# A change to a kernel

A Trainium2 kernel in raw Bass. Each change is traced through the code before it is run; then its result is given, and at the end why.

## The inputs

From the reference program:

~~~python
D_MODEL = 2048
BATCH = 1
SEQ = 256
DEPTH = 2
CHUNK = 64
N_MIXERS = 2
N_FOX = (DEPTH + 1) // 2
N_RWKV = DEPTH // 2
FOX_HEADS = 16
FOX_HEAD_DIM = D_MODEL // FOX_HEADS
Q_BLOCK = 128
RWKV_HEAD_DIM = 64
RWKV_HEADS = D_MODEL // RWKV_HEAD_DIM
DECAY_LORA = 96
AAA_LORA = 96
GATE_LORA = 256
D_FF = 5632
CONV_WIDTH = 3
NORM_EPS = 1e-6
GN_EPS = 64e-5
kernel_name = "hybrid_fox_rwkv7_convffn_adaln"
_drawn_inputs = setup_inputs
def setup_inputs(seed: int = 0) -> dict:
    key = jax.random.key(seed)
    ks = jax.random.split(key, 32)
    D, F, H, N = D_MODEL, D_FF, FOX_HEADS, RWKV_HEAD_DIM
    nrm = lambda k, shape, s: jax.random.normal(k, shape, jnp.float32) * s
    return {
        "x": nrm(ks[0], (BATCH, SEQ, D), 1.0),
        "c": nrm(ks[1], (BATCH, D), 1.0),
        "mod_w": nrm(ks[2], (DEPTH, D, 6 * D), 0.5 * D ** -0.5),
        "mod_b": nrm(ks[3], (DEPTH, 6 * D), 0.01),
        "norm_g": 1.0 + nrm(ks[4], (DEPTH, 4, D), 0.05),
        "fox_w_in": nrm(ks[5], (N_FOX, D, 3 * D + H), D ** -0.5),
        "fox_b_f": jax.random.uniform(ks[6], (N_FOX, H), jnp.float32, 1.0, 5.0),
        "fox_w_out": nrm(ks[7], (N_FOX, D, D), D ** -0.5),
        "rwkv_mu": jax.random.uniform(ks[8], (N_RWKV, 6, D), jnp.float32),
        "rwkv_w0": jax.random.uniform(ks[9], (N_RWKV, D), jnp.float32, -6.0, -1.0),
        "rwkv_w1": nrm(ks[10], (N_RWKV, D, DECAY_LORA), D ** -0.5),
        "rwkv_w2": nrm(ks[11], (N_RWKV, DECAY_LORA, D), 0.1 * DECAY_LORA ** -0.5),
        "rwkv_a0": nrm(ks[12], (N_RWKV, D), 0.1),
        "rwkv_a1": nrm(ks[13], (N_RWKV, D, AAA_LORA), D ** -0.5),
        "rwkv_a2": nrm(ks[14], (N_RWKV, AAA_LORA, D), 0.1 * AAA_LORA ** -0.5),
        "rwkv_g1": nrm(ks[15], (N_RWKV, D, GATE_LORA), D ** -0.5),
        "rwkv_g2": nrm(ks[16], (N_RWKV, GATE_LORA, D), GATE_LORA ** -0.5),
        "rwkv_k_k": 0.85 + nrm(ks[17], (N_RWKV, D), 0.05),
        "rwkv_k_a": 1.0 + nrm(ks[18], (N_RWKV, D), 0.05),
        "rwkv_r_k": nrm(ks[19], (N_RWKV, RWKV_HEADS, N), 0.1),
        "rwkv_w_r": nrm(ks[20], (N_RWKV, D, D), D ** -0.5),
        "rwkv_w_k": nrm(ks[21], (N_RWKV, D, D), D ** -0.5),
        "rwkv_w_v": nrm(ks[22], (N_RWKV, D, D), D ** -0.5),
        "rwkv_w_o": nrm(ks[23], (N_RWKV, D, D), D ** -0.5),
        "rwkv_gn_w": 1.0 + nrm(ks[24], (N_RWKV, D), 0.05),
        "rwkv_gn_b": nrm(ks[25], (N_RWKV, D), 0.01),
        "ffn_w_in": nrm(ks[26], (DEPTH, D, 2 * F), D ** -0.5),
        "ffn_conv_w": nrm(ks[27], (DEPTH, CONV_WIDTH, 2 * F), CONV_WIDTH ** -0.5),
        "ffn_conv_b": nrm(ks[28], (DEPTH, 2 * F), 0.01),
        "ffn_w_out": nrm(ks[29], (DEPTH, F, D), F ** -0.5),
    }
def setup_inputs(seed=0):
    import zlib
    import numpy as np
    out = dict(_drawn_inputs(seed))
    spreads = {}
    factors = {'rwkv_w1': 8.0,
     'rwkv_w2': 8.0,
     'rwkv_a0': 4.289,
     'rwkv_a1': 4.235,
     'rwkv_a2': 4.248,
     'rwkv_gn_w': 4.083,
     'rwkv_gn_b': 8.0,
     'ffn_conv_b': 8.0}
    for name, (base, spread) in spreads.items():
        noise = np.random.default_rng([zlib.crc32(name.encode()), seed]).standard_normal(out[name].shape)
        drawn = base * np.exp(spread * noise) if base else spread * noise
        out[name] = __import__('jax').numpy.asarray(drawn.astype(out[name].dtype))
    for name, factor in factors.items():
        out[name] = (out[name] * factor).astype(out[name].dtype)
    return out
~~~

## The kernel

This version passes the check below. Parts that the changes do not touch are left out, as marked.

~~~python
import math
from contextlib import ExitStack
import numpy as np
import concourse.bass as bass
from concourse import mybir
F32 = mybir.dt.float32
F32R = mybir.dt.float32r
I32 = mybir.dt.int32
ALU = mybir.AluOpType
ACT = mybir.ActivationFunctionType
AX_X = mybir.AxisListType.X
ds = bass.ds
P = 128
D = 2048
S = 256
FF = 5632
KT = D // P
FT = FF // P
TT = S // P
SLAB = 256
NSLAB = D // SLAB
HEADS = 16
LORA = 96
HD = 64
CH = S // HD
# ... lines 26 to 35 left out
C_CONVW = 544
C_CONVB = C_CONVW + 6 * 2 * FT
C_ALL = C_CONVB + 2 * 2 * FT
MODT = 96
# ... lines 40 to 116 left out
class Steps:
# ... lines 118 to 120 left out
    def inc(self, name):
        n = self.next - len(self.first)
        due = self.first[self.next] if n < 0 else self.names[n % len(self.names)]
        assert due == name, (due, name)
        self.next += 1
        return self.sem, 1
    def at(self, name, i=0):
        if name in self.first:
            return self.sem, self.first.index(name) + 1
        return self.sem, i * len(self.names) + (len(self.first) + self.names.index(name) + 1)
    def ended(self, i):
        assert self.first
        return self.sem, i * len(self.names) + len(self.first)
def at_start(i, n):
    return isinstance(i, int) and i == 0 and n <= 0
# ... lines 136 to 142 left out
def trunk(nc, a, out):
# ... lines 144 to 154 left out
    ph_chunk = Phase(8, "m" * KT, gemv=2)
# ... lines 156 to 161 left out
    with ctx:
# ... lines 163 to 167 left out
        O_XS = O_X + 4 * KT * S
        O_RAW = O_XS + 8 * KT * S
        O_HI = O_RAW + NR * 4096
        O_LO = O_HI + NH * 4096
        O_ACT = O_LO + NH * 4096
        O_SMALL = O_ACT + 8 * FT * S
        def at(name, offset, shape, dt=F32):
            n = 4
            for s in shape[1:]:
                n *= s
            return nc.alloc_sbuf_tensor_at(name, shape, dt, offset=offset), offset + n
# ... lines 179 to 204 left out
        rs = take(small, "rs", [P, S])
# ... lines 206 to 243 left out
        rk, _ = at("rk", O_ACT, [P, KT, 2, S])
        O_V = O_ACT + 8 * KT * S
        O_HB = O_V + 8 * KT * S
        vfm, _ = at("vfm", O_V, [P, KT, S])
# ... lines 248 to 252 left out
        ta = take(r, "ta", [LORA, S])
# ... lines 254 to 257 left out
        r1 = [O_XS, O_RAW]
        r2 = [O_HI, O_ACT]
        r3 = [O_V + 4 * KT * S, o_hb_end]
        U = [P, 2, S]
        sig = take(r1, "sig", [P, 2, 2, S])
        dec = take(r1, "dec", U)
        kkr = take(r1, "kkr", U)
        sqk = take(r1, "sqk", U)
        tmpa = take(r1, "tmpa", U)
        kp = take(r1, "kp", U)
        pinv = take(r1, "pinv", U)
        bneg = take(r1, "bneg", U)
        zsb = take(r1, "zsb", [P, 2, CH, HD])
        lnm = take(r1, "lnm", [P, 2, CH, HD])
        pcum = take(r1, "pcum", [P, 2, CH, HD + 1])
        csum = take(r1, "csum", [P, 2 * CH * HD])
        keep = take(r1, "keep", [P, 2 * CH * HD])
        khat, vloc = pinv, tmpa
# ... lines 276 to 278 left out
        gate = [take(r2, f"gate{q}", U) for q in range(2)]
        bonv = [take(r2, f"bonv{q}", U) for q in range(2)]
# ... lines 281 to 284 left out
        lw = take(r3, "lw", [P, 4, SLAB])
        yc = take(r3, "yc", U)
        sqy = take(r3, "sqy", U)
        ysb = take(r3, "ysb", U)
        pend = [take(small, f"pend{q}", [P, 2, CH]) for q in range(2)]
# ... lines 290 to 292 left out
        nr8 = take(r1, "nr8", [P, 8])
        sd8 = take(r1, "sd8", [P, 8])
        nrb = take(small, "nrb", [P, 8, HD])
        sdb = take(r3, "sdb", [P, 8, HD])
# ... lines 297 to 301 left out
        ps = [duo[b // 2][:, b % 2, :] for b in range(4)]
# ... lines 303 to 306 left out
        eps = [con[:, K_EPS:K_EPS + 1], con[:, K_EPS + 1:K_EPS + 2]]
# ... lines 308 to 318 left out
        def steps(name, names, first=""):
            return Steps(sem(name), names, first)
# ... lines 321 to 339 left out
        at_a = steps("at_a", "e00 e01 e10 e11 hi0 hi1")
        up = [dict(a1=steps(f"up{n}_a1", "t0 t1 g"), a2=steps(f"up{n}_a2", "t0 t1 hi"),
                   s1=steps(f"up{n}_s1", "side"), s2=steps(f"up{n}_s2", "side"),
                   u1=steps(f"up{n}_u1", "u"), u2=steps(f"up{n}_u2", "u"),
                   v1=steps(f"up{n}_v1", "p0 p1 c0 c1"), v2=steps(f"up{n}_v2", "p0 p1 c0 c1 prod lo"),
                   z=steps(f"up{n}_z", "zero")) for n in range(2)]
        lo_a = steps("lo_a", "tw ta tg")
        mix_zero = steps("mix_zero", "zero")
# ... lines 348 to 357 stand in the diff
        pr_v = steps("pr_v", "ub0 arb0 lk0 ub1 arb1 lk1 ln tb "
                     + " ".join(f"u{n}p{p}" for n in range(1, LEVELS) for p in range(2)), "hka nka hw0 one keep cz cst pone")
        sc_pe = steps("sc_pe", " ".join(f"rhs{c} sa{c} m{c} y{c}" for c in range(CH - 1)) + f" rhs{CH - 1} sa{CH - 1} "
                      f"y{CH - 1} mean var vx")
        sc_a = steps("sc_a", " ".join(f"rhs{c} sa{c}" for c in range(CH)) + " y sqy sd hi")
        sc_v = steps("sc_v", "st0a st0b " + " ".join(f"sp{c}a sp{c}b st{c}a st{c}b" for c in range(1, CH - 1))
                     + " yc rd rs yn gn0 gn1 bo o lo", "first")
        fin_pe = steps("fin_pe", " ".join(f"x{n}" for n in range(8)))
# ... lines 366 to 377 left out
        def flat(t):
            return t[:, :, :].rearrange("p a s -> p (a s)")
# ... lines 380 to 402 left out
        def waited(engine):
            engine.nop(nofuse=True)
# ... lines 405 to 416 left out
        def _(sp):
# ... lines 418 to 480 left out
            sp.wait_ge(*norm[2]["a"].at("hi7"))
            sp.dma_start(lvl[:, :, :], a["consts"][:, K_LEVEL:K_LEVEL + LEVELS * P].rearrange(
                "p (l s) -> p l s", l=LEVELS)).then_inc(lvl_in, 16)
            def lora_second(i):
                sp.dma_start(lw[0:LORA, 0, :], a["rwkv_w2"][0][:, ds(i * SLAB, SLAB)]).then_inc(lw_in, 16)
                sp.dma_start(lw[0:LORA, 1, :], a["rwkv_a2"][0][:, ds(i * SLAB, SLAB)]).then_inc(lw_in, 16)
                sp.dma_start(lw[:, 2:4, :], a["rwkv_g2"][0].rearrange("(k p) n -> p k n", p=P)[
                    :, :, ds(i * SLAB, SLAB)]).then_inc(lw_in, 16)
            def gemv_pieces(i, ks):
                for k in ks:
                    slot = ph_chunk.raw(k)
                    if not at_start(i, k - NR + 1):
                        sp.wait_ge(gemv_used, i * (KT // 2) + ((k - NR) // 2 + 1))
                    u, kt = divmod(2 * k, KT)
                    sp.dma_start(slots[slot].rearrange("p (k n) -> p k n", k=2),
                                 mod_w[1][:, kt:kt + 2, ds(i * 1024 + (32 * P + u * 512), 512)]).then_inc(raw_in[slot], 16)
# ... lines 497 to 507 stand in the diff
            sp.wait_ge(gemv_used, ph_chunk.iters * KT // 2)
            out_pieces(ph_rwkv_out, w_o, 4)
            up_pieces(1)
            out_pieces(ph_down[1], w_down[1], DOWN_PIECES)
            for n in range(8):
                sp.wait_ge(*fin_a.at(f"x{n}"))
                cols = slice((n // 2) * 4 * P, (n // 2 + 1) * 4 * P)
                sp.dma_start(out[0].rearrange("(t p) d -> p t d", p=P)[:, n % 2, cols],
                             xout[:, n % 2, cols]).then_inc(out_done, 16)
            sp.wait_ge(out_done, 16 * 8)
        @block.gpsimd
        def _(pool):
            def sum_squares(n):
                o = outp[n]
                for s in range(NSLAB - 1):
                    pool.wait_ge(*o["a"].at("sq", s))
                    src = sq[:, 2 * s:2 * s + 2, :].rearrange("p t s -> p (t s)")
                    if s == 0:
                        pool.tensor_copy(sqsum[:, :], src).then_inc(*o["g"].inc("add"))
                    else:
                        pool.wait_ge(*o["g"].at("add", s - 1))
                        pool.tensor_tensor(sqsum[:, :], sqsum[:, :], src, ALU.add).then_inc(*o["g"].inc("add"))
            sum_squares(0)
            sum_squares(1)
            def products(i, q):
                t0, g_ = i * 2, hd_g
                if at_start(i, 0):
# ... lines 535 to 542 stand in the diff
                pool.tensor_copy(pcol[:, 3, :], col[:, ds(t0 + C_RK, 2)]).then_inc(*g_.inc("c3"))
                pool.tensor_copy(kkr[:, :, :], rk[:, ds(t0, 2), 1, :]).then_inc(*g_.inc("k"))
                pool.wait_ge(*g_.at("k", i))
                waited(pool)
                for p in range(2):
                    pool.tensor_scalar(kkr[:, p, :], kkr[:, p, :], pcol[:, 0, p:p + 1], None,
                                       ALU.mult).then_inc(*g_.inc(f"kk{p}"))
                pool.wait_ge(*g_.at("kk1", i))
                pool.tensor_tensor(sqk[:, :, :], kkr[:, :, :], kkr[:, :, :], ALU.mult).then_inc(*g_.inc("sqk"))
                for p in range(2):
                    pool.wait_ge(*hd_a.at(f"sa{p}", i))
                    waited(pool)
                    pool.tensor_scalar(tmpa[:, p, :], sig[:, 1, p, :], pcol[:, 1, p:p + 1], pcol[:, 2, p:p + 1],
                                       ALU.mult, ALU.add).then_inc(*g_.inc(f"t{p}"))
                pool.wait_ge(*g_.at("t1", i))
# ... lines 558 to 572 stand in the diff
            products(1, 1)
            with pool.Fori(1, ph_chunk.iters // 2) as i2:
                products(i2 * 2, 0)
                products(i2 * 2 + 1, 1)
# ... lines 577 to 579 left out
        def _(sc):
# ... lines 581 to 615 left out
            def out_proj(n, ph, per_slab, following=None):
                o = outp[n]
                def result(i, s):
                    slab = i * 4 + s
                    sc.wait_ge(w_used, ph.weight(i, (s + 1) * per_slab - 1))
                    src = ps[s][:, :].rearrange("p (m t) -> p m t", m=2)
# ... lines 622 to 671 left out
            def fox_q(i):
                sc.wait_ge(w_used, ph_fox.weight(i, 3))
                sc.activation(qf[:, :, :], ps[0][:, :].rearrange("p (m t) -> p m t", m=2), ACT.Copy,
                              scale=float(P) ** -0.5).then_inc(*fx_a.inc("q"))
# ... lines 676 to 722 left out
            def up_proj(n):
# ... lines 724 to 728 left out
                def taps(i, half, steps_):
                    sc.wait_ge(*s["u2" if half else "u1"].at("u", i))
                    for m in range(2):
                        c = i * 2 + (half * FT + m)
                        sc.activation(vb[:, 2 * half + m, :], ub[:, 2 * half + m, 2:S + 2], ACT.Identity,
                                      bias=col[:, ds(c + (C_CONVB + 2 * FT * n), 1)],
                                      scale=col[:, ds(c + (C_CONVW + 2 * FT * (3 * n + 2)), 1)]).then_inc(
# ... lines 736 to 832 left out
            def sigmoids(i):
                t0 = i * 2
                sc.wait_ge(*hd_pe.at("lora", i))
                for b, nm in enumerate(("sw", "sa")):
# ... lines 837 to 856 stand in the diff
                    if turn:
                        sc.wait_ge(*sc_pe.at(name, n_))
                        sc.activation((rhs_s if name[0] == "r" else sa)[:, :, :].rearrange("p a s -> p (a s)"),
                                      bank[:, 0:2 * HD], ACT.Copy).then_inc(*sc_a.inc(name))
                def tokens_out(name, dst, b):
                    if prep:
# ... lines 863 to 865 left out
                def z_out(n):
                    if prep:
                        for p in range(2):
                            sc.wait_ge(*pr_pe.at(f"z{n}p{p}", i))
                            sc.activation(zsb[:, p, :, :].rearrange("p c s -> p (c s)"), ps[p][:, 0:S],
                                          ACT.Copy).then_inc(*pr_a.inc(f"z{n}p{p}"))
                def gemv_result(u):
                    if prep:
                        sc.wait_ge(gemv_used, i * (KT // 2) + 4 * (u + 1))
                        sc.activation(mfin[:, 0:512], ps[7][:, :], ACT.Copy).then_inc(gemv_out, 1)
# ... lines 876 to 878 left out
                out("sa0", ps[5])
                tokens_out("k", ktok, 3)
                for c in range(1, CH):
                    out(f"rhs{c}", ps[4])
                    out(f"sa{c}", ps[5])
# ... lines 884 to 909 stand in the diff
            x_hi(3)
            up_proj(1)
            out_proj(3, ph_down[1], DOWN_PIECES)
            for n in range(8):
# ... lines 914 to 917 left out
        def _(v):
# ... lines 919 to 943 left out
            def adaln_out(ph, i, u=0):
                n = unit_cols[ph] // P
                t = i * (n * ph.units) + (unit_tile0[ph] + u * n)
                v.wait_ge(mod_summed, ph.unit(i, u))
                v.tensor_tensor(mod[:, ds(t, n)], pmod[:, 0:n], col[:, ds(t + C_MODB, n)], ALU.add).then_inc(mod_written, 1)
# ... lines 949 to 973 left out
            def x_norm(n):
                s = norm[n]
                layer, which = divmod(n, 2)
                scale = MODT * layer + 3 * KT * which + KT
# ... lines 978 to 1221 left out
            for j in range(3):
# ... lines 1223 to 1227 left out
                def rkv_body(i, first):
                    def both(what):
# ... lines 1230 to 1243 left out
            v.tensor_tensor(ncol[:, :], ncol[:, :], hka[:, :], ALU.add).then_inc(*pr_v.inc("nka"))
            v.tensor_scalar(hw0[:, :, :], col[:, C_W0:C_W0 + 2 * KT].rearrange("p (b t) -> p b t", b=2), 0.5, None,
                            ALU.mult).then_inc(*pr_v.inc("hw0"))
            v.memset(keep[:, :], 1.0).then_inc(*pr_v.inc("one"))
            v.wait_ge(*pr_v.at("one"))
            v.memset(keep[:, :].rearrange("p (c s) -> p c s", s=HD)[:, :, 0:1], 0.0).then_inc(*pr_v.inc("keep"))
            v.memset(cst[:, :, :], 0.0).then_inc(*pr_v.inc("cz"))
            v.wait_ge(*pr_v.at("cz"))
            v.tensor_copy(cst[:, :, 0], cact[:, :]).then_inc(*pr_v.inc("cst"))
            v.memset(pcum[:, :, :, 0:1], 1.0).then_inc(*pr_v.inc("pone"))
            v.nop().then_inc(*sc_v.inc("first"))
            def decays(i, q):
                c_ = hd_v
                if at_start(i, 0):
                    v.wait_ge(*pr_v.at("pone"))
                v.wait_ge(*hd_a.at("sw1", i))
                v.tensor_scalar(sig[:, 0, :, :], sig[:, 0, :, :], 0.5, 0.5, ALU.mult, ALU.add).then_inc(*c_.inc("sig"))
                v.wait_ge(*c_.at("sig", i))
                v.tensor_tensor_scan(csum[:, :], keep[:, :], sig[:, 0, :, :].rearrange("p a s -> p (a s)"), 0.0,
# ... lines 1263 to 1270 stand in the diff
                v.reciprocal(nr8[:, :], nr8[:, :]).then_inc(*c_.inc("nr"))
                v.wait_ge(*c_.at("nr", i))
# ... lines 1273 to 1280 stand in the diff
            def decay_r(i, q):
                c_, t0 = hd_v, i * 2
                for p in range(2):
                    last = v.tensor_tensor(rr[q][:, p, :, 1, :],
                                           rk[:, ds(t0 + p, 1), 0, :].rearrange("p a (c s) -> p (a c) s", s=HD),
                                           pcum[:, p, :, 1:HD + 1], ALU.mult)
                last.then_inc(*c_.inc("r1"))
            def bonus(i, q):
                v.wait_ge(*hd_pe.at("bon", i))
                v.tensor_tensor(bonv[q][:, :, :], ps[5][:, :].rearrange("p (m t) -> p m t", m=2),
                                vfm[:, ds(i * 2, 2), :], ALU.mult).then_inc(*hd_v.inc("bonv"))
            def b_k(i):
                c_ = hd_v
                v.wait_ge(*hd_g.at("t1", i))
                v.wait_ge(*c_.at("r1", i))
                v.scalar_tensor_tensor(bneg[:, :, :], sig[:, 1, :, :], 1.0, kkr[:, :, :], ALU.add, ALU.mult).then_inc(
                    *c_.inc("kka"))
                v.wait_ge(*c_.at("kka", i))
                v.wait_ge(*hd_a.at("pinv", i))
                v.scalar_tensor_tensor(flat(bneg), flat(bneg), -0.5, flat(pinv), ALU.mult, ALU.mult).then_inc(
                    *c_.inc("bneg"))
                v.wait_ge(*c_.at("bneg", i))
                v.wait_ge(*hd_g.at("kp", i))
                v.tensor_tensor(flat(khat), flat(kp), flat(pinv), ALU.mult).then_inc(*c_.inc("khat"))
            def chunk_head(i, q):
                decays(i, q)
# ... lines 1307 to 1312 stand in the diff
                def decayed(c):
                    if not turn:
                        return
                    v.wait_ge(*sc_v.at(f"st{c - 1}b", n_))
                    for p in range(2):
                        v.tensor_scalar(std[:, p, :], st[:, c % 2, p, :], pend[w][:, p, c:c + 1], None,
                                        ALU.mult).then_inc(*sc_v.inc(f"sp{c}" + "ab"[p]))
                def state(c):
                    if not turn:
                        return
                    if c:
                        v.wait_ge(*sc_v.at(f"sp{c}b", n_))
                    v.wait_ge(*sc_pe.at(f"m{c}", n_))
                    if c == 0:
                        for p in range(2):
                            v.tensor_scalar(st[:, 1, p, :], ps[4][:, P + p * HD:P + p * HD + HD],
                                            pend[w][:, p, 0:1], None, ALU.mult).then_inc(*sc_v.inc("st0" + "ab"[p]))
# ... lines 1330 to 1334 left out
                def masked(p):
                    if not prep:
                        return
                    bank = ps[p][:, :].rearrange("p (c u s) -> p c u s", c=CH, u=2)
# ... lines 1339 to 1344 left out
                    v.tensor_tensor(arb[q][:, p, :, :], bank[:, :, 1, :], mask(K_MBK + HD, CH), ALU.mult).then_inc(
                        *pr_v.inc(f"arb{p}"))
                    v.wait_ge(*pr_pe.at(f"pk{p}", i))
                    v.tensor_tensor(lka[q][:, p, :, :, :].rearrange("p c u s -> p c (u s)"),
                                    ps[2 + p][:, :].rearrange("p (c s) -> p c s", c=CH),
                                    con[:, K_MBK:K_MBK + P].unsqueeze(1).broadcast_to([P, CH, P]),
                                    ALU.mult).then_inc(*pr_v.inc(f"lk{p}"))
                def doubled(n, p):
                    if not prep:
                        return
                    v.wait_ge(*pr_pe.at(f"u{n}p{p}", i))
                    waited(v)
                    if n == LEVELS - 1:
                        v.copy_predicated(ut[q][:, p, :, 0, :], level(n, 0, CH),
                                          ps[2 + p][:, :].rearrange("p (c u s) -> p c u s", c=CH, u=2)[:, :, 0, :]
                                          ).then_inc(*pr_v.inc(f"u{n}p{p}"))
                    else:
                        v.copy_predicated(
# ... lines 1363 to 1370 stand in the diff
                state(1)
                decayed(2)
                masked(1)
                state(2)
                if prep:
                    v.wait_ge(*pr_pe.at("ln", i))
                    both = ps[0][:, :].rearrange("p (c s) -> p c s", s=HD)
                    v.tensor_tensor(lnm[:, :, :, :].rearrange("p a c s -> p (a c) s"), both, mask(K_ML, 2 * CH),
# ... lines 1379 to 1434 stand in the diff
            x_norm(3)
            up_proj(1)
            out_proj(3, ph_down[1])
        @block.tensor
        def _(pe):
            def slab(ph, i, w0_, n, bank, src, tokens=False, ready=None, only=None):
# ... lines 1441 to 1475 left out
            def adaln_sum(ph, i, u=0):
                if ph is ph_chunk:
                    pe.wait_ge(gemv_out, 2 * i + (u + 1))
                else:
                    pe.wait_ge(raw_done, ph.done(i, ph.m_at[u * KT + KT - 1]))
                if not at_start(i, ph.unit0 + u):
                    pe.wait_ge(mod_written, ph.unit(i, u - 1))
                n = unit_cols[ph] // P
                for t in range(n):
                    last = pe.matmul(pmod[:, t:t + 1], mfin[:, t * P:t * P + P], ones[:, 0:1], start=True, stop=True,
                                     skip_group_check=True)
                last.then_inc(mod_summed, 1)
# ... lines 1488 to 1606 left out
            for j, (w0_, nw_) in enumerate(((0, 2), (2, 2))):
                for q in range(nw_):
# ... lines 1609 to 1611 left out
                    for k in range(8):
                        kt = 8 * q + k
                        for h, (w_, s_) in enumerate(((whi, 0), (whi, 1), (wlo, 0))):
                            wk = w_[:, ph_lora.half(w), :, :].rearrange("p k n -> p (k n)")[:, k * LORA:(k + 1) * LORA]
                            last = pe.matmul(ps[4 + j][0:LORA, 0:S], wk, mix_to(j)[:, kt, s_, :], start=kt == 0 and h == 0,
# ... lines 1617 to 1619 left out
            for j in range(3):
                with pe.Fori(0, 4) as i:
                    paired_slab(ph_rkv[j], i, 0, 0, mix_to(3 + j), ready=lambda r_: mix_lo.at("lo", 8 * (3 + j) + r_))
                    paired_slab(ph_rkv[j], i, 4, 2, mix_to(3 + j))
# ... lines 1624 to 1649 stand in the diff
                    for t in range(TT):
                        last = small_mm(bank[:, p * S + t * P:p * S + t * P + P],
                                        src[:, 4 * p + 2 * t:4 * p + 2 * t + 2, :].rearrange("p a s -> p (a s)"), ident)
                last.then_inc(*name)
            def gemv(i, u, b):
                if b == 0 and not at_start(i, ph_chunk.unit0 + u):
                    pe.wait_ge(mod_written, ph_chunk.unit(i, u - 1))
                for k in (8 * u + 2 * b, 8 * u + 2 * b + 1):
                    pe.wait_ge(raw_in[ph_chunk.raw(k)], ph_chunk.landed(i, k))
                waited(pe)
                for k in (8 * u + 2 * b, 8 * u + 2 * b + 1):
                    for e in range(2):
                        kt = (2 * k + e) % KT
                        g = kt % 4
                        last = pe.matmul(ps[7][32 * g:32 * g + 32, :], cst[:, kt, :],
                                         slots[ph_chunk.raw(k)][:, 512 * e:512 * e + 512], start=b == 0, stop=b == 3,
# ... lines 1666 to 1684 stand in the diff
            def chunk_lap(i, q, prep=True, turn=True, ahead=True):
                c_, n_, w = pr_pe, i - 1, 1 - q
                def turned(name, bank, src, *ready):
                    for r_ in ready:
                        pe.wait_ge(*r_)
                    waited(pe)
# ... lines 1691 to 1695 left out
                    last_.then_inc(*c_.inc(name))
                def by_kk_r(name, bank, src, p, *ready):
                    for r_ in ready:
                        pe.wait_ge(*r_)
                    waited(pe)
# ... lines 1701 to 1748 left out
                def z_mm(n):
                    if not prep:
                        return
                    for p in range(2):
                        pe.wait_ge(*(pr_v.at("tb", i) if n == 1 else pr_v.at(f"u{n - 1}p{p}", i)))
                        waited(pe)
                        for c in range(CH):
                            for h in heads:
                                last_ = small_mm(ps[p][h, c * HD:(c + 1) * HD], lnm[h, p, c, :],
                                                 ut[q][h, p, c, 0, :])
                        last_.then_inc(*c_.inc(f"z{n}p{p}"))
                def u_mm(n):
                    if not prep:
                        return
                    for p in range(2):
                        pe.wait_ge(*pr_a.at(f"z{n}p{p}", i))
                        waited(pe)
                        for c in range(CH):
                            for h in heads:
                                last_ = small_mm(ps[2 + p][h, c * P:c * P + HD], ut[q][h, p, c, 1, :], zsb[h, p, c, :])
                                if n < LEVELS - 1:
                                    last_ = small_mm(ps[2 + p][h, c * P + HD:(c + 1) * P], zsb[h, p, c, :],
# ... lines 1771 to 1784 stand in the diff
                    turned("ktok", ps[3], khat, hd_v.at("khat", i))
                state_y(0)
                rhs(1)
                if prep:
                    by_kk_r("pb0", ps[0], bneg, 0)
                solve(1)
                if prep:
                    by_kk_r("pk0", ps[2], khat, 0, pr_a.at("bt", i))
# ... lines 1793 to 1803 left out
                if prep:
                    pe.wait_ge(*pr_v.at("arb0", i))
                    waited(pe)
                    for p in range(2):
                        for c in range(CH):
                            for h in heads:
                                last = small_mm(ps[0][h, (p * CH + c) * HD:(p * CH + c + 1) * HD],
                                                rr[q][h, p, c, 0, :], bneg[h, p, c * HD:(c + 1) * HD])
                    last.then_inc(*c_.inc("ln"))
                solve(3)
# ... lines 1814 to 1861 stand in the diff
            up_proj(1)
            out_proj(3, ph_down[1], DOWN_PIECES, up[1]["v2"].at("lo", UP_ITERS - 1))
            for n in range(8):
                pe.wait_ge(*outp[3]["v"].at(f"x{n // 2}"))
# ... lines 1866 to 1888 left out
~~~

## The check

Each version is built for the chip and then run in the instruction-level simulator with its race detector on. The run must end, and the outputs must be finite and agree with the reference within bounds. A version can fail by a data race, a semaphore race, a deadlock, NaN or inf, wrong values, a read of memory that it has not written, or a refusal by the build. The simulator fills memory that was never written with NaN and refuses most reads of bytes that still belong to an earlier tile.

## Change 1, to the kernel above

~~~diff
--- before.py
+++ after.py
@@ -348,10 +348,10 @@
         mix_now, mix_sum, mix_hi, mix_lo = (steps(f"mix_{n}", n) for n in ("now", "sum", "hi", "lo"))
         rk_a = [steps(f"rk_a{n}", "s0 s1") for n in range(3)]
         rk_v = [steps(f"rk_v{n}", "s0 s1") for n in range(3)]
-        hd_pe = steps("hd_pe", "lora n2 nx bon")
-        hd_a = steps("hd_a", "sw0 sw1 sa0 sa1 pc pinv gate nrm")
-        hd_v = steps("hd_v", "sig cs pend nmx nr nrc kkn r0 r1 bonv kka bneg khat")
-        hd_g = steps("hd_g", "c0 c1 c2 c3 k kk0 kk1 sqk t0 t1 kp rk rk0 rk1 v ui")
+        hd_pe = steps("hd_pe", "lora lg n2 nx bon")
+        hd_a = steps("hd_a", "sw0 sw1 sa0 sa1 nrm pc pinv gate")
+        hd_v = steps("hd_v", "sig cs nmx nr nrc pend kkn r0 r1 kka bneg khat bonv")
+        hd_g = steps("hd_g", "c0 c1 c2 c3 k kk0 kk1 sqk t0 t1 kp v rk rk0 rk1 ui")
         pr_pe = steps("pr_pe", "vtok btok ktok pb0 pk0 pb1 pk1 ln "
                       + " ".join(f"z{n}p0 z{n}p1 u{n}p0 u{n}p1" for n in range(1, LEVELS)))
         pr_a = steps("pr_a", "vt bt kt " + " ".join(f"z{n}p{p}" for n in range(1, LEVELS) for p in range(2)))
@@ -497,11 +497,11 @@
             sp.wait_ge(w_used, ph_rkv[2].weight(3, 7))
             lora_second(0)
             for i in range(2):
-                sp.wait_ge(*hd_pe.at("lora", i))
+                sp.wait_ge(*hd_pe.at("lg", i))
                 lora_second(i + 1)
                 gemv_pieces(i, range(KT))
             with sp.Fori(2, ph_chunk.iters - 1) as i:
-                sp.wait_ge(*hd_pe.at("lora", i))
+                sp.wait_ge(*hd_pe.at("lg", i))
                 lora_second(i + 1)
                 gemv_pieces(i, range(KT))
             gemv_pieces(ph_chunk.iters - 1, range(KT))
@@ -535,8 +535,6 @@
                     pool.wait_ge(*pr_v.at("pone"))
                 else:
                     pool.wait_ge(*pr_pe.at("ln", i - 1))
-                if not at_start(i, 0) and not at_start(i - 1, 0):
-                    pool.wait_ge(*sc_v.at("yc", i - 2))
                 pool.tensor_copy(pcol[:, 0, :], col[:, ds(t0 + C_KK, 2)]).then_inc(*g_.inc("c0"))
                 pool.tensor_copy(pcol[:, 1, :], hka[:, ds(t0, 2)]).then_inc(*g_.inc("c1"))
                 pool.tensor_copy(pcol[:, 2, :], ncol[:, ds(t0, 2)]).then_inc(*g_.inc("c2"))
@@ -558,15 +556,17 @@
                 waited(pool)
                 pool.tensor_tensor(kp[:, :, :], tmpa[:, :, :], rk[:, ds(t0, 2), 1, :], ALU.mult).then_inc(*g_.inc("kp"))
                 pool.wait_ge(*g_.at("kp", i))
-                pool.wait_ge(*hd_v.at("cs", i))
                 waited(pool)
+                pool.tensor_copy(vloc[:, :, :], vfm[:, ds(t0, 2), :]).then_inc(*g_.inc("v"))
                 pool.tensor_tensor(dec[:, :, :], kp[:, :, :], rk[:, ds(t0, 2), 0, :], ALU.mult).then_inc(*g_.inc("rk"))
                 pool.wait_ge(*g_.at("rk", i))
                 waited(pool)
                 for p in range(2):
                     pool.tensor_scalar(dec[:, p, :], dec[:, p, :], pcol[:, 3, p:p + 1],
                                        None, ALU.mult).then_inc(*g_.inc(f"rk{p}"))
-                pool.tensor_copy(vloc[:, :, :], vfm[:, ds(t0, 2), :]).then_inc(*g_.inc("v"))
+                if not at_start(i, 0) and not at_start(i - 1, 0):
+                    pool.wait_ge(*sc_v.at("yc", i - 2))
+                    waited(pool)
                 pool.tensor_copy(ut[q][:, :, :, :, :].rearrange("p a c u s -> p (a c u) s"),
                                  i64.unsqueeze(1).broadcast_to([P, 2 * CH * 2, HD])).then_inc(*g_.inc("ui"))
             products(0, 0)
@@ -837,20 +837,25 @@
                     for p in range(2):
                         sc.activation(sig[:, b, p, :], ps[4 + b][:, p * S:p * S + S], ACT.Tanh,
                                       bias=hw0[:, b, ds(t0 + p, 1)], scale=0.5).then_inc(*hd_a.inc(f"{nm}{p}"))
-            def norms(i, q, again):
+            def key_norm(i):
+                sc.wait_ge(*hd_pe.at("n2", i))
+                sc.activation(nr8[:, :], ps[5][:, 0:8], ACT.Sqrt).then_inc(*hd_a.inc("nrm"))
+            def decay_products(i):
                 sc.wait_ge(*hd_v.at("cs", i))
                 sc.activation(pairs(pcum)[:, :, 1:HD + 1], csum[:, :].rearrange("p (c s) -> p c s", s=HD), ACT.Exp,
                               scale=DECAY_RATE).then_inc(*hd_a.inc("pc"))
                 sc.activation(flat(pinv), csum[:, :], ACT.Exp, scale=-DECAY_RATE).then_inc(*hd_a.inc("pinv"))
+            def gates(i, q, again):
+                sc.wait_ge(*hd_pe.at("lg", i))
                 if again:
                     sc.wait_ge(*sc_v.at("o", i - 2))
                 sc.activation(flat(gate[q]), ps[6][:, :], ACT.Copy).then_inc(*hd_a.inc("gate"))
-                sc.wait_ge(*hd_pe.at("n2", i))
-                sc.activation(nr8[:, :], ps[4][:, 0:8], ACT.Sqrt).then_inc(*hd_a.inc("nrm"))
             def chunk_head(i, q):
                 sc.wait_ge(*pr_v.at("pone"))
                 sigmoids(i)
-                norms(i, q, False)
+                key_norm(i)
+                decay_products(i)
+                gates(i, q, False)
             def chunk_lap(i, q, prep=True, turn=True, ahead=True):
                 n_ = i - 1
                 def out(name, bank):
@@ -884,26 +889,31 @@
                 if turn:
                     sc.wait_ge(*sc_pe.at(f"y{CH - 1}", n_))
                     sc.activation(flat(ysb), ps[6][:, :], ACT.Copy).then_inc(*sc_a.inc("y"))
+                if ahead:
+                    sigmoids(i + 1)
                 z_out(1)
                 if turn:
                     sc.wait_ge(*sc_v.at("yc", n_))
                     sc.activation(sqy[:, :, :], yc[:, :, :], ACT.Square).then_inc(*sc_a.inc("sqy"))
+                z_out(2)
+                gemv_result(0)
+                if ahead:
+                    key_norm(i + 1)
+                if turn:
                     sc.wait_ge(*sc_pe.at("var", n_))
-                    sc.activation(sd8[:, :], ps[5][:, 0:8], ACT.Sqrt, bias=eps[1], scale=1.0 / HD).then_inc(
+                    sc.activation(sd8[:, :], ps[5][:, 8:16], ACT.Sqrt, bias=eps[1], scale=1.0 / HD).then_inc(
                         *sc_a.inc("sd"))
-                gemv_result(0)
-                z_out(2)
-                if ahead:
-                    sigmoids(i + 1)
                 z_out(3)
                 if ahead:
-                    norms(i + 1, 1 - q, turn)
+                    decay_products(i + 1)
                 z_out(4)
+                gemv_result(1)
+                z_out(5)
+                if ahead:
+                    gates(i + 1, 1 - q, turn)
                 if turn:
                     sc.wait_ge(*sc_v.at("o", n_))
                     sc.activation(act[:, ds(n_ * 2, 2), 0, :], yc[:, :, :], ACT.Copy).then_inc(*sc_a.inc("hi"))
-                gemv_result(1)
-                z_out(5)
             chunk_laps(sc, chunk_head, chunk_lap)
             out_proj(2, ph_rwkv_out, 4, ph_up[1])
             x_squares(3, lambda g: outp[2]["v"].at(f"x{g}"))
@@ -1263,8 +1273,6 @@
                                      ALU.mult, ALU.add).then_inc(*c_.inc("cs"))
             def kk_norm(i, q):
                 c_ = hd_v
-                v.wait_ge(*hd_a.at("pc", i))
-                v.tensor_copy(pend[q][:, :, :], pcum[:, :, :, HD]).then_inc(*c_.inc("pend"))
                 v.wait_ge(*hd_a.at("nrm", i))
                 v.tensor_scalar(nr8[:, :], nr8[:, :], 1e-12, None, ALU.max).then_inc(*c_.inc("nmx"))
                 v.wait_ge(*c_.at("nmx", i))
@@ -1273,8 +1281,10 @@
                 v.tensor_copy(nrb[:, :, :], nr8[:, :].unsqueeze(2).broadcast_to([P, 8, HD])).then_inc(*c_.inc("nrc"))
             def kk_r(i, q):
                 c_ = hd_v
+                v.wait_ge(*hd_a.at("pc", i))
+                v.tensor_copy(pend[q][:, :, :], pcum[:, :, :, HD]).then_inc(*c_.inc("pend"))
                 v.wait_ge(*hd_pe.at("nx", i))
-                v.tensor_tensor(flat(kkr), flat(kkr), ps[4][:, :], ALU.mult).then_inc(*c_.inc("kkn"))
+                v.tensor_tensor(flat(kkr), flat(kkr), ps[5][:, :], ALU.mult).then_inc(*c_.inc("kkn"))
                 v.wait_ge(*c_.at("kkn", i))
                 v.tensor_tensor(rr[q][:, :, :, 0, :].rearrange("p a c s -> p (a c) s"), chunks(kkr),
                                 pairs(pcum)[:, :, 0:HD], ALU.mult).then_inc(*c_.inc("r0"))
@@ -1307,6 +1317,7 @@
                 kk_norm(i, q)
                 kk_r(i, q)
                 decay_r(i, q)
+                b_k(i)
                 bonus(i, q)
             def chunk_lap(i, q, prep=True, turn=True, ahead=True):
                 n_, w = i - 1, 1 - q
@@ -1363,8 +1374,6 @@
                             ut[q][:, p, :, :, :].rearrange("p c u s -> p c (u s)"),
                             lvl[:, n, :].bitcast(I32).unsqueeze(1).broadcast_to([P, CH, P]),
                             ps[2 + p][:, :].rearrange("p (c s) -> p c s", c=CH)).then_inc(*pr_v.inc(f"u{n}p{p}"))
-                if prep:
-                    b_k(i)
                 state(0)
                 decayed(1)
                 masked(0)
@@ -1379,56 +1388,59 @@
                                     ALU.mult).then_inc(*pr_v.inc("ln"))
                     v.copy_predicated(ut[q][:, :, :, 1, :].rearrange("p a c s -> p (a c) s"), level(0, 1, 2 * CH),
                                       both).then_inc(*pr_v.inc("tb"))
+                if ahead:
+                    decays(i + 1, w)
+                doubled(1, 0)
+                doubled(1, 1)
                 if turn:
                     v.wait_ge(*sc_pe.at("mean", n_))
                     v.scalar_tensor_tensor(flat(yc), ps[4][:, :], -1.0 / HD, flat(ysb), ALU.mult, ALU.add).then_inc(
                         *sc_v.inc("yc"))
-                doubled(1, 0)
-                doubled(1, 1)
+                doubled(2, 0)
+                doubled(2, 1)
+                if prep:
+                    adaln_out(ph_chunk, i, 0)
+                if ahead:
+                    kk_norm(i + 1, w)
                 if turn:
                     v.wait_ge(*sc_a.at("sd", n_))
                     v.reciprocal(sd8[:, :], sd8[:, :]).then_inc(*sc_v.inc("rd"))
                     v.wait_ge(*sc_v.at("rd", n_))
                     v.tensor_copy(sdb[:, :, :], sd8[:, :].unsqueeze(2).broadcast_to([P, 8, HD])).then_inc(
                         *sc_v.inc("rs"))
+                doubled(3, 0)
+                doubled(3, 1)
+                if turn:
                     v.wait_ge(*sc_pe.at("vx", n_))
-                    v.tensor_tensor(flat(yc), flat(yc), ps[5][:, :], ALU.mult).then_inc(*sc_v.inc("yn"))
-                doubled(2, 0)
+                    v.tensor_tensor(flat(yc), flat(yc), ps[4][:, :], ALU.mult).then_inc(*sc_v.inc("yn"))
+                if ahead:
+                    kk_r(i + 1, w)
+                    decay_r(i + 1, w)
+                doubled(4, 0)
+                doubled(4, 1)
+                if ahead:
+                    b_k(i + 1)
                 if turn:
                     v.wait_ge(*sc_v.at("yn", n_))
                     for p in range(2):
                         v.tensor_scalar(yc[:, p, :], yc[:, p, :], col[:, ds(n_ * 2 + (C_GNW + p), 1)],
                                         col[:, ds(n_ * 2 + (C_GNB + p), 1)], ALU.mult, ALU.add).then_inc(
                                             *sc_v.inc(f"gn{p}"))
-                doubled(2, 1)
+                doubled(5, 0)
+                doubled(5, 1)
                 if turn:
                     v.wait_ge(*sc_v.at("gn1", n_))
                     v.tensor_tensor(flat(yc), flat(yc), flat(bonv[w]), ALU.add).then_inc(*sc_v.inc("bo"))
                     v.wait_ge(*sc_v.at("bo", n_))
                     v.tensor_tensor(flat(yc), flat(yc), flat(gate[w]), ALU.mult).then_inc(*sc_v.inc("o"))
+                if ahead:
+                    bonus(i + 1, w)
                 if prep:
-                    adaln_out(ph_chunk, i, 0)
-                if ahead:
-                    decays(i + 1, w)
-                doubled(3, 0)
-                doubled(3, 1)
-                if ahead:
-                    kk_norm(i + 1, w)
-                    kk_r(i + 1, w)
-                doubled(4, 0)
-                doubled(4, 1)
-                if ahead:
-                    decay_r(i + 1, w)
+                    adaln_out(ph_chunk, i, 1)
                 if turn:
                     v.wait_ge(*sc_a.at("hi", n_))
                     v.tensor_tensor(act[:, ds(n_ * 2, 2), 1, :], yc[:, :, :],
                                     act[:, ds(n_ * 2, 2), 0, :].bitcast(F32), ALU.subtract).then_inc(*sc_v.inc("lo"))
-                if ahead:
-                    bonus(i + 1, w)
-                doubled(5, 0)
-                doubled(5, 1)
-                if prep:
-                    adaln_out(ph_chunk, i, 1)
             chunk_laps(v, chunk_head, chunk_lap)
             out_proj(2, ph_rwkv_out, ph_up[1])
             x_root(3)
@@ -1624,26 +1636,30 @@
             pe.wait_ge(*lo_a.at("tg"))
             def small_mm(dst, lhs, rhs, start=True, stop=True):
                 return pe.matmul(dst, lhs, rhs, start=start, stop=stop, skip_group_check=True)
-            def loras(i, again):
+            def loras(i):
                 pe.wait_ge(lw_in, i * 48 + 48)
-                if again:
-                    pe.wait_ge(*sc_v.at("yn", i - 2))
                 for p in range(2):
                     small_mm(ps[4][:, p * S:p * S + S], lw[0:LORA, 0, p * P:p * P + P], tw[:, :])
-                    small_mm(ps[5][:, p * S:p * S + S], lw[0:LORA, 1, p * P:p * P + P], ta[:, :])
+                    last = small_mm(ps[5][:, p * S:p * S + S], lw[0:LORA, 1, p * P:p * P + P], ta[:, :])
+                last.then_inc(*hd_pe.inc("lora"))
+            def lora_gate(i, again):
+                if again:
+                    pe.wait_ge(*sc_a.at("y", i - 2))
+                for p in range(2):
                     for k in range(2):
                         last = small_mm(ps[6][:, p * S:p * S + S], lw[:, 2 + k, p * P:p * P + P], tg[:, k, :],
                                         k == 0, k == 1)
-                last.then_inc(*hd_pe.inc("lora"))
+                last.then_inc(*hd_pe.inc("lg"))
             def wide(bank, src, name):
                 for p in range(2):
                     last = small_mm(bank[:, p * S:p * S + S], blk, src[:, p, :])
                 last.then_inc(*name)
-            def compact(bank, src, name):
+            def compact(bank, at, src, name):
                 both = con[:, K_BLK:K_BLK + P].rearrange("p (h s) -> p h s", h=2)[:, :, 0]
                 for p in range(2):
                     for t in range(TT):
-                        last = small_mm(bank[:, 4 * p + 2 * t:4 * p + 2 * t + 2], src[:, p, t * P:t * P + P], both)
+                        last = small_mm(bank[:, at + 4 * p + 2 * t:at + 4 * p + 2 * t + 2],
+                                        src[:, p, t * P:t * P + P], both)
                 last.then_inc(*name)
             def spread_out(bank, src, name):
                 for p in range(2):
@@ -1666,19 +1682,21 @@
                                          skip_group_check=True, tile_position=(0, 32 * g))
                 last.then_inc(gemv_used, 1)
             def kk_norms(i):
-                pe.wait_ge(*hd_a.at("sw1", i))
+                pe.wait_ge(*hd_a.at("sa1", i))
                 pe.wait_ge(*hd_g.at("sqk", i))
-                compact(ps[4], sqk, hd_pe.inc("n2"))
+                compact(ps[5], 0, sqk, hd_pe.inc("n2"))
             def kk_spread(i):
                 pe.wait_ge(*hd_v.at("nrc", i))
                 waited(pe)
-                spread_out(ps[4], nrb, hd_pe.inc("nx"))
+                spread_out(ps[5], nrb, hd_pe.inc("nx"))
             def bonuses(i):
                 pe.wait_ge(*hd_g.at("rk1", i))
+                pe.wait_ge(*hd_v.at("kkn", i))
                 wide(ps[5], dec, hd_pe.inc("bon"))
             def chunk_head(i, q):
                 pe.wait_ge(*pr_v.at("pone"))
-                loras(i, False)
+                loras(i)
+                lora_gate(i, False)
                 kk_norms(i)
                 kk_spread(i)
                 bonuses(i)
@@ -1771,14 +1789,14 @@
                                                      ut[q][h, p, c, 1, :])
                         last_.then_inc(*c_.inc(f"u{n}p{p}"))
                 if prep:
-                    pe.wait_ge(*pr_v.ended(i))
                     pe.wait_ge(*hd_v.at("bonv", i))
                     turned("vtok", ps[1], vloc, hd_g.at("v", i))
                 else:
-                    pe.wait_ge(*pr_v.ended(i))
                     pe.wait_ge(*sc_v.ended(n_))
                 rhs(0)
+                pe.wait_ge(*pr_v.ended(i))
                 if prep:
+                    pe.wait_ge(*hd_a.at("gate", i))
                     turned("btok", ps[2], bneg, hd_v.at("bneg", i))
                 solve(0)
                 if prep:
@@ -1814,48 +1832,54 @@
                 if prep:
                     gemv(i, 0, 2)
                 state_y(3)
+                if ahead:
+                    loras(i + 1)
+                z_mm(1)
                 if prep:
                     gemv(i, 0, 3)
-                z_mm(1)
+                if ahead:
+                    lora_gate(i + 1, turn)
+                u_mm(1)
                 if turn:
                     pe.wait_ge(*sc_a.at("y", n_))
+                    if ahead:
+                        pe.wait_ge(*hd_a.at("sw1", i + 1))
                     wide(ps[4], ysb, sc_pe.inc("mean"))
-                u_mm(1)
+                z_mm(2)
+                if ahead:
+                    kk_norms(i + 1)
+                if prep:
+                    adaln_sum(ph_chunk, i, 0)
+                u_mm(2)
                 if turn:
                     pe.wait_ge(*sc_a.at("sqy", n_))
-                    compact(ps[5], sqy, sc_pe.inc("var"))
-                z_mm(2)
-                if turn:
-                    pe.wait_ge(*sc_v.at("rs", n_))
-                    waited(pe)
-                    spread_out(ps[5], sdb, sc_pe.inc("vx"))
-                if ahead:
-                    loras(i + 1, turn)
-                u_mm(2)
-                if prep:
-                    adaln_sum(ph_chunk, i, 0)
+                    if ahead:
+                        pe.wait_ge(*hd_a.at("nrm", i + 1))
+                    compact(ps[5], 8, sqy, sc_pe.inc("var"))
                 z_mm(3)
                 if prep:
                     gemv(i, 1, 0)
                 u_mm(3)
+                if turn:
+                    pe.wait_ge(*sc_v.at("rs", n_))
+                    waited(pe)
+                    spread_out(ps[4], sdb, sc_pe.inc("vx"))
                 if ahead:
-                    kk_norms(i + 1)
+                    kk_spread(i + 1)
+                z_mm(4)
                 if prep:
                     gemv(i, 1, 1)
-                z_mm(4)
-                if ahead:
-                    kk_spread(i + 1)
+                u_mm(4)
                 if prep:
                     gemv(i, 1, 2)
-                u_mm(4)
                 if ahead:
                     bonuses(i + 1)
+                z_mm(5)
                 if prep:
                     gemv(i, 1, 3)
-                z_mm(5)
+                u_mm(5)
                 if prep:
                     adaln_sum(ph_chunk, i, 1)
-                u_mm(5)
             chunk_laps(pe, chunk_head, chunk_lap)
             out_proj(2, ph_rwkv_out, 4, sc_v.ended(8))
             x_sum(3)
~~~

### Trace

1. The hunks, in order.
 - Names: `hd_pe` gains `lg`; `hd_a`, `hd_v` and `hd_g` are reordered.
 - SP: waits `lg` before overwriting `lw`.
 - Pool: the `yc` wait moves down to the `ut` fill, the `cs` wait goes, and `vloc` is written earlier.
 - ScalarE: `norms` splits into `key_norm`, `decay_products` and `gates`; the lap is reordered; `sd` reads `ps[5][:, 8:16]`.
 - VectorE: `pend` moves to `kk_r`, `kkn` reads `ps[5]`, `b_k` runs one lap ahead, `yn` reads `ps[4]`.
 - TensorE: `loras` splits, `compact` takes a column, the banks of n2, nx and vx change, `pr_v.ended` moves, a `gate` wait is added, and the lap is reordered.

2. `inc` asserts name order. VectorE emits sig cs | nmx nr nrc | pend kkn r0 | r1 | kka bneg khat | bonv, both in the head and ahead in a lap, which is the new `hd_v`. ScalarE emits sw0 sw1 sa0 sa1, nrm, pc pinv, gate. TensorE emits lora, lg, n2, nx, bon. Pool emits ... kp v rk rk0 rk1 ui. `sc_pe` keeps mean var vx, `sc_a` keeps y sqy sd hi, and `sc_v` keeps yc rd rs yn gn0 gn1 bo o lo. No assertion fires.

3. `lw` has one copy. `lora_second(i + 1)` follows `hd_pe.at("lg", i)`. The gate products are the last readers of `lw`, and matmuls complete in program order by the Trainium skill's TensorE page, so `lg` covers `loras` too. The count `i * 48 + 48` needs all three DMAs of each lap, and the next three start only after `lg`. SP issues `gemv_pieces(i)` before waiting `lg(i+1)`, and `gemv(i,0,3)` now precedes `lg(i+1)`, so its pieces are already queued. No cycle.

4. Bank 4, middle lap i=3 (n_=2). `rhs(0)` writes `ps[4]`. The last reader was `yn` of turn 1 in lap 2. TensorE waits `hd_v.at("bonv", 3)`, and VectorE issues that bonus after that `yn`. `loras(4)` then follows `state_y(3)`, without the old `yn` wait. Its earlier readers are the ScalarE rhs copies and `state(c)`, whose results feed the solves and rhs steps that precede it. The waits inside `rhs`, `solve` and `state_y` are left out, but their operands need those copies. `mean` waits `sw1(4)`, the reader of the lora product. `vx` overwrites the mean after `rs`, issued after `yc` has read it. Closed.

5. Bank 5, same lap. n2 waits `sa1(4)`. `compact(ps[5], 8, ...)` writes columns 8-15 after `nrm(4)` has read 0-7, so no collision. Does its start flag matter? It clears bits, not data, and columns 0-7 are consumed. Then `spread_out(ps[5], nrb, ...)` covers the bank: does it race with `sd`? `kk_spread` waits only `nrc`, which VectorE issues before it sees `sd`. TensorE has, however, just waited `sc_v.at("rs", n_)` for vx, and rs follows the `sc_a.at("sd", n_)` wait. In lap 0 there is no sd. `bonuses` waits `kkn`, and the next lap waits `bonv`. Closed.

6. Bank 6. `lora_gate(i + 1, turn)` waits `sc_a.at("y", i - 1)`, the copy out of this bank. The next write is `state_y(0)` in lap i+1, after `hd_a.at("gate", i+1)`. In lap 0, `lora_gate(1, False)` follows the `gate(0)` wait before btok. Lap 8 has no prep, but lap 7 already waited `gate(7)`.

7. The `pr_v.ended(i)` wait now follows vtok and `rhs(0)`. vtok writes `ps[1]`, last read by `z5p1`, and `u_mm(5)` waited `pr_a` for that. btok writes `ps[2]`, and ktok later writes `ps[3]`, both read by `doubled(5, p)`; these come after `ended`. `ut` is first needed by the solve, also after it. The body of `rhs` is left out; `lk1` of the earlier lap was seen through later `pr_v` waits in z_mm.

8. Who orders `gate[w]` before VectorE's `o`? Formerly nrm followed gate; now it precedes it. VectorE later waits `hd_a.at("sw1", i + 1)`, whose count exceeds gate(i), before `o` of turn i. The overwrite waits `sc_v.at("o", i - 2)`. `bonv[w]` is rewritten by `bonus(i + 1, w)` after VectorE's own wait on `bo`.

9. `b_k` ahead: `bneg(i+1)` is written in lap i while pb and ln of lap i read `bneg(i)`. VectorE waits `hd_g.at("t1", i + 1)`, and Pool began that lap with `pr_pe.at("ln", i)`, the last reader. `khat` shares `pinv`: ScalarE's `pinv(i+1)` waits `cs(i+1)`, behind sw1 and `lora(i+1)`, which TensorE completes after pk1 and ln. `sig[:, 1]` is rewritten behind the same `lora(i+1)`, and ln(i) needed bneg(i), hence kka(i). `csum` is rewritten after VectorE has waited `pinv(i)`.

10. Remaining buffers. `pcum` is rewritten after cs(i+1), which follows r0, r1 and pend of i. `pend[w]` is rewritten after all `state` and `decayed` calls. `rr[w]` is rewritten after nx(i+1), hence after the turn's matmuls. `nrb` is rewritten after nrm(i+1), which comes through n2(i+1), issued after nx(i). `sdb` is likewise protected by var.

11. Pool: did the removed `cs` wait protect `dec`? Its reader bon(i-1) precedes ln(i-1). On the first trip kp(0) still sits behind sa1(0) and lora(0), so the old contents of that region are finished with. `vloc` overwrites `tmpa` after the `kp` wait, and vtok(i-1) precedes ln(i-1). The `yc` wait is needed only for `ut[q]`, read by solves of turn i-2, and it still precedes `ui`. `pcol` is Pool's own.

12. Cycles in lap i.
 - TensorE order: lora, z1, gemv03, lg, u1, mean, z2, n2, sum0, u2, var, z3, gemv10, u3, vx, nx, z4, gemv11, u4, gemv12, bon, z5, gemv13, u5, sum1.
 - ScalarE order: y, sigmoids, z1, sqy, z2, result0, nrm, sd, z3, pc/pinv, z4, result1, z5, gate, hi.
 - VectorE order: decays, u1, yc, u2, out0, kk_norm, rd/rs, u3, yn, kk_r, r1, u4, b_k, gn, u5, bo/o, bonus, out1, lo.
 Each wait points to something issued earlier on its producer: result1 needs gemv13 before z5's copy, and TensorE issues gemv13 before u5; gemv10 needs out0, which needs only sum0; gate needs `o`, which needs u5 and not gate(i+1). Pool's ui(i+1) needs yc(i-1), issued in lap i. No cycle.

13. First and last laps. Lap 0 has turn false, so `again` and the lora gate's y wait are off. Laps without `ahead` drop the sw1 and nrm waits together with the writes they guard. The lap splitting is left out. `hi` writes `act` over the same pair of `rk`, whose readers in products and decay_r ran two laps earlier, or in the head. Operands stay legal: Pool touches only SBUF, and `yn`, `yc` and `kkn` each read one PSUM input.

14. No fault was found. The riskiest new access is the full write of `ps[5]` by `kk_spread` next to `sd`'s read of columns 8-15; `pe.wait_ge(*sc_v.at("rs", n_))` just before closes it. The remaining doubt lies in the left-out waits of `rhs` and the lap split. The forecast is a pass.

Verdict before the run: it passes the check (chance of passing: 87 in 100).

### Result

The version passed the check. It also gave the right result on a Trainium2 chip.

## Why change 1 passed

A near version failed with a data race:

~~~text
PsumBankConflict: PSUM bank conflict (core 0): PE WRITE(ps5) and the earlier Activation READ(ps5) both use PSUM bank 5, partitions 0-31, and nothing orders them: the earlier instruction is Activation instruction #1110 and engine PE is only synchronized with Activation instructions through #1109.
Prior Instruction I-4177 : ACT Activation wait:S[hd_pe]>=R[Activation_tmp_4174] out=[dt.float32@nr8_151_set:[[8, 128], [1, 8]]] in=[dt.float32@ps5_set:[[512, 128], [1, 8]], 0, 1, 0] func=ActivationFunctionType.Sqrt  update:S[hd_a]++1
[cut]
~~~

From that version to this one:

~~~diff
--- before.py
+++ after.py
@@ -1854,4 +1854,6 @@
                 if turn:
                     pe.wait_ge(*sc_a.at("sqy", n_))
+                    if ahead:
+                        pe.wait_ge(*hd_a.at("nrm", i + 1))
                     compact(ps[5], 8, sqy, sc_pe.inc("var"))
                 z_mm(3)
~~~

Change 1 puts two small results in bank 5. ScalarE's `key_norm(i + 1)` reads `ps[5][:, 0:8]`, and TensorE then writes `compact(ps[5], 8, sqy, ...)` into columns 8 to 15. The columns are disjoint, but the Trainium skill's PSUM page says that two engines collide by bank and 32-partition quadrant, whatever the address.

The wait on `sqy` does not order the pair. ScalarE issues `sqy`, `z_out(2)`, `gemv_result(0)` and only then `key_norm`. TensorE's `adaln_sum(ph_chunk, i, 0)` waits `gemv_out`, which reaches the instruction just before the Sqrt. Only `pe.wait_ge(*hd_a.at("nrm", i + 1))` covers the Sqrt itself.

The near version lacks that wait and its `if ahead:`. Its message names a PE write of ps5 against Activation instruction #1110, I-4177, the Sqrt from ps5 into `nr8`, with PE synchronized only through #1109. That #1109 is `gemv_result(0)`'s copy is likely. The message prints no PE instruction, so `var` as the writer is also likely; the differing lines point to it.

The rule comes from the message and agrees with the skill page. The `wide(ps[4], ysb, ...)` write has the matching guard `hd_a.at("sw1", i + 1)`. This version passed in the simulator and, separately, on the chip; the near version on a chip is not run.

The trace in hindsight. The forecast was right. Step 5 decided it: "after `nrm(4)` has read 0-7" is the ordering that matters, though it quoted no wait, and step 14 ranked `kk_spread` beside `sd` as the riskiest access instead.

Step 13 is false in "drop the sw1 and nrm waits together with the writes they guard": `wide(ps[4], ysb, ...)` and `compact(ps[5], 8, ...)` stand under `if turn:` and remain. What goes without `ahead` is the ScalarE reads in `sigmoids` and `key_norm`.

Step 12 is false in "which needs only sum0": `adaln_out(ph_chunk, i, 0)` also stands behind `yc` and `doubled(2, 1)` on VectorE's queue. TensorE issues `u_mm(2)` before `gemv(i, 1, 0)`, so no cycle arises.

Step 8 is too broad in "VectorE later waits `hd_a.at("sw1", i + 1)`": turn 7 has no `sw1(8)`. There the wait on `sc_a.at("sd", n_)` orders `gate(7)` before `o`, because ScalarE issued `gate(7)` before that `sd`.

Steps 4, 7 and 13 rested partly on left-out bodies of `rhs`, `solve` or the lap split; the pass settles those doubts for the simulator.

To carry over. When a reordering lets two engines use different columns of one PSUM bank and quadrant, check that each access, read or write, waits, directly or through another engine, for a count raised by the other engine's last earlier access to that bank and quadrant or by a compute instruction or a drain after it on that engine's queue, not by an instruction ahead of that access there.
